# A change to a kernel

A Trainium2 kernel in raw Bass. Each change is traced through the code before it is run; then its result is given, and at the end why.

## The inputs

From the reference program:

~~~python
D_MODEL = 1024
BATCH = 1
SEQ = 512
DEPTH = 1
CHUNK = 64
D_MIX = D_MODEL
D_A = D_MIX // 2
D_B = D_MIX - D_A
H_A = 8
DH_A = D_A // H_A
H_B = 8
DH_B = D_B // H_B
SGU_BLOCK = 128
Q_BLOCK = 128
D_FF = 2816
N_SUB = 3
OFF_Z_A = 0
OFF_Q = 2 * D_A
OFF_K = OFF_Q + D_B
OFF_V = OFF_K + D_B
OFF_F = OFF_V + D_B
N_IN = OFF_F + H_B
EPS = 1e-6
NEG_INF = -1e30
_first_inputs = first_inputs
_narrow_inputs = first_inputs
D_MIX_2 = D_MODEL
D_RWKV = D_MIX_2 // 2
D_CONV = D_MIX_2 - D_RWKV
HEAD_SIZE = 64
N_HEADS = D_RWKV // HEAD_SIZE
LORA_W = 64
LORA_A = 64
LORA_G = 128
CONV_WIDTH = 31
D_SHIFT = 3 * D_RWKV + LORA_W + LORA_A + LORA_G
D_IN = D_SHIFT + 2 * D_CONV
RMS_EPS = 1e-6
GN_EPS = 64e-5
LN_EPS = 1e-5
DECAY_SCALE = math.exp(-0.5)
_first_inputs_2 = second_inputs
_narrow_inputs_2 = second_inputs
DEPTH_3 = 2
ROPE_THETA = 10000.0
A_HEADS = D_MODEL // 128
A_HEAD_DIM = 64
D_A_3 = A_HEADS * A_HEAD_DIM
IDX_HEADS = 8
IDX_DIM = 32
TOPK_MAX = 256
B_HEADS = D_MODEL // 256
def setup_inputs(seed=0):
    out = dict(first_inputs(seed))
    for name, value in second_inputs(seed + 1).items():
        if name != "x":
            out[name + "_2"] = value
    for name, value in third_inputs(seed + 2).items():
        if name != "x":
            out[name + "_3"] = value
    return out
def setup_inputs(seed=0):
    import zlib
    import numpy as np
    out = dict(_drawn_inputs(seed))
    spreads = {}
    factors = {'ffn1_norm_post_2': 2.754,
     'g_mix_3': 8.0,
     'lam_q1_3': 8.0,
     'lam_k1_3': 8.0,
     'lam_q2_3': 8.0,
     'lam_k2_3': 8.0,
     'g_subln_3': 25.296,
     'g_ffn_3': 8.0,
     'g_final_3': 8.881}
    for name, (base, spread) in spreads.items():
        noise = np.random.default_rng([zlib.crc32(name.encode()), seed]).standard_normal(out[name].shape)
        drawn = base * np.exp(spread * noise) if base else spread * noise
        out[name] = jnp.asarray(drawn.astype(out[name].dtype))
    for name, factor in factors.items():
        out[name] = (out[name] * factor).astype(out[name].dtype)
    return out
~~~

## The kernel

This version passes the check below. Parts that the changes do not touch are left out, as marked.

~~~python
from contextlib import ExitStack
import numpy as np
import concourse.bass as bass
from concourse import mybir
F32 = mybir.dt.float32
F32R = mybir.dt.float32r
BF16 = mybir.dt.bfloat16
ACT = mybir.ActivationFunctionType
ALU = mybir.AluOpType
AX = mybir.AxisListType.X
P = 128
S = 512
D = 1024
KD = D // P
# ... lines 15 to 25 left out
ORDER = [4, 5, 6, 7, 0, 1, 2, 3]
EPS = 1e-6
BIG = 1.0e30
# ... lines 29 to 33 left out
    def add(self, name, k=1):
        self.n[name] = self.n.get(name, 0) + k
        return self.n[name]
class Chain:
    def __init__(self, eng, sem):
        self.eng, self.sem, self.n = eng, sem, 0
    def __call__(self, ins):
        self.n += 1
        ins.then_inc(self.sem, 1)
        self.eng.wait_ge(self.sem, self.n)
    def mark(self, ins):
        self.n += 1
        ins.then_inc(self.sem, 1)
# ... lines 47 to 63 left out
def whole_plan():
    return dict(ada=True, final="g_final", subs=[
# ... lines 66 to 76 left out
def build_program(nc, T, plan):
# ... lines 78 to 81 left out
    with ctx:
# ... lines 83 to 86 left out
        A = sb("A", [P, KF, S])
# ... lines 88 to 93 left out
        ONES = sb("ONES", [P, P])
        PV = sb("PV", [P, T["pv"].shape[1]])
# ... lines 96 to 101 left out
        with nc.sbuf_tensor("HH", [P, KD, S], F32R) as HH, nc.sbuf_tensor("HL", [P, KD, S], F32R) as HL, \
# ... lines 103 to 105 left out
        Y, SQ = A[:, 0:KD, :], A[:, KD:2 * KD, :]
        PS = [ctx.enter_context(nc.psum_tensor(f"PS{b}", [P, S], F32)) for b in range(8)]
        cols, cn = T["cols"], T["cncols"]
        sems = {}
        def sem(name):
            if name not in sems:
                sems[name] = ctx.enter_context(nc.semaphore(name))
            return sems[name]
        def col(name, m, n=1):
            for what, at in (("shift", 0), ("pre", KD), ("post", 2 * KD)):
                if name.startswith(what) and name[len(what):].isdigit():
                    c = int(name[len(what):]) * 3 * KD + at + m
                    return CV[:, c:c + n]
            return PV[:, cols[name] + m:cols[name] + m + n]
        def const(name, n=P, rows=slice(0, P)):
            return CN[rows, cn[name]:cn[name] + n]
        EPS_COL = PV[:, cols["eps"]:cols["eps"] + 1]
        raw_loaded = [sem("raw_loaded0"), sem("raw_loaded1")]
# ... lines 124 to 130 stand in the diff
        sq_added = sem("sq_added")
        sq_done, stat_done, ln_done = sem("sq_done"), sem("stat_done"), sem("ln_done")
        r0_done, r_done = sem("r0_done"), sem("r_done")
        y_evac, x_done, t_ready = sem("y_evac"), sem("x_done"), sem("t_ready")
        hh_done, hl_done, out_done = sem("hh_done"), sem("hl_done"), sem("out_done")
        silu_done, act_ready = sem("silu_done"), sem("act_ready")
        gate_scaled, up_scaled = sem("gate_scaled"), sem("up_scaled")
        ah_done, al_done = sem("ah_done"), sem("al_done")
        stored = sem("stored")
        N_PARAMS = 2 * 16
        def ada_raw(a):
            n = a % ADA_SLOTS
# ... lines 143 to 148 stand in the diff
            else:
                n = a - ADA_FIRST
                eng.wait_ge(ada_loaded[n % ADA_SLOTS], 16 * (n // ADA_SLOTS + 1) + 16 // ADA_SLOTS * i)
        def out_wait(eng, t, sub, j):
            if sub["kind"] == "ffn":
                if j < KD - 1:
                    eng.wait_ge(out_done, t("out") + j + 1)
                else:
                    eng.wait_ge(w_used, t("w"))
            elif j % 2 == 0:
                eng.wait_ge(out_done, t("out") + j // 2 + 1)
            else:
                eng.wait_ge(w_used, t("w") - 3 + j // 2)
        def post_copies(s):
            return (4, 5, 6) if plan["ada"] and s == 0 else (4, 5)
        def deferred(s):
            return 0 < s < len(plan["subs"]) and plan["subs"][s]["kind"] == "ffn" and plan["subs"][s]["shift"] is None
# ... lines 166 to 179 left out
        IDB, MKC, MKB = (sb(n, [P, P], BF16) for n in ("IDB", "MKC", "MKB"))
# ... lines 181 to 207 left out
        def turn_plan(pairs, beside):
# ... lines 209 to 214 left out
            last = {n: max(x for x, y in enumerate(turns) if y[1] == n) for n in range(len(pairs))}
            return slots, turns, last
        def turn_bank(t, slots, key):
            return PS[TURN_BANKS[(t("slots") + slots.index(key)) % 2]]
        def pe_attention(pe, t, pairs, before_scores=lambda n: None, before_turns=lambda: None, beside={}, add=None,
# ... lines 220 to 226 left out
            def additions(pair, x, i):
                added = pair["added"](x, i)
                for a, (left, right, c0) in enumerate(added):
                    last = nc.tensor.matmul(score_bank(x, i)[:, c0:c0 + right.shape[-1]], left, right, start=False,
                                            stop=a == len(added) - 1)
# ... lines 232 to 255 left out
            def free_bank(key):
                s = slots.index(key)
# ... lines 258 to 262 left out
            def turn(n, k):
# ... lines 264 to 276 left out
                released.append((pt_evac, e0 + turns.index(("turn", n, k)) + 1))
            def attend(n):
# ... lines 279 to 286 left out
                for a, b in enumerate((0, 1, 3, 2)):
                    if b in needs:
                        pe.wait_ge(pt_evac, e0 + turns.index(("turn", n, needs[b])) + 1)
# ... lines 290 to 311 left out
        def act_attention(act, t, pairs, beside={}, between=lambda n: None, after_scores=lambda n: None):
            g0, e0 = t("pairs"), t("turns_done")
            slots, turns, last_turn = turn_plan(pairs, beside)
            def exps(n, part):
# ... lines 316 to 323 left out
                for i in PARTS[part]:
                    for x in range(2):
                        c = STAT_AT[i][x]
                        last = nc.scalar.activation(probs(pair, g, x, i), score_bank(x, i), ACT.Exp,
                                                    bias=ATT[:, g % 2, 1, c:c + 1], scale=pair["scale"],
                                                    accum_out=ATT[:, g % 2, 2, c:c + 1])
                last.then_inc(exp_done, 1)
            def copy_turned(n, k):
                if ("turn", n, k) not in slots:
                    return
                e = e0 + turns.index(("turn", n, k))
# ... lines 335 to 341 left out
                nc.scalar.activation(to, src, ACT.Copy).then_inc(pt_evac, 1)
# ... lines 343 to 355 left out
        def dve_attention(dve, t, pairs, chain, beside={}, between=lambda n: None, meanwhile=lambda n: None, weighed=lambda n: None):
            g0 = t("pairs")
            slots, turns, _ = turn_plan(pairs, beside)
            def maxima(n, part):
# ... lines 360 to 368 left out
                nc.vector.tensor_scalar(ATT[:, g % 2, 1, PART_STATS[part]], ATT[:, g % 2, 0, PART_STATS[part]], -pair["scale"],
# ... lines 370 to 418 left out
        def pe_token_unit(pe, t, h, w, u, banks, free=lambda i: None, order=range(NT)):
            h["unit_arrives"](w + u)
            wh, wl = (x[:, (w + u) % 2, :].rearrange("p (k c) -> p k c", k=4) for x in (WH, WL))
            for n, i in enumerate(order):
# ... lines 423 to 433 left out
        def act_token_blocks(act, t, used, evacuate, order=range(NT)):
            tokens = t.add("tokens", TOKEN_BLOCKS) - TOKEN_BLOCKS
            for n, i in enumerate(order):
# ... lines 437 to 454 left out
        def pairs_fox():
            def pair(m):
                def added(x, i):
# ... lines 458 to 460 left out
                return dict(two=True, q=lambda i: Q1[:, m, i * P:(i + 1) * P], k=lambda w: K1[:, m, 0:w], added=added, scale=1.0,
                            v=lambda x, k: VA1[:, k, (2 * m + x) * 64:(2 * m + x + 1) * 64], dest=YB1[:, m, :], minus=None, p=PB1)
            return [pair(m) for m in range(4)]
        def pool_mix1(pool):
            if plan["ada"]:
# ... lines 466 to 471 left out
        def pe_mix1(pe, t, sub, h):
# ... lines 473 to 510 left out
            def sums_before(n):
                if n == 0:
                    pe.wait_ge(r_done, t("norms"))
                if n == 3:
                    h["norm"](4, bank=PS[1], part=(0, 1))
            pe_attention(pe, t, pairs_fox(), before_attend=sums_before, after_first=lambda: h["norm"](4, bank=PS[BANK_O]))
            h["norm"](4, bank=PS[1], part=(2, 3))
            t.add("w", 11)
        def act_mix1(act, t, sub, h):
# ... lines 520 to 523 left out
            chain(nc.scalar.activation(F1, PS[0][0:8, :], ACT.Identity, bias=PV[0:8, cols["fox_b"]:cols["fox_b"] + 1]))
# ... lines 525 to 537 left out
            for n in (5, 6):
                done(n)
                for c in range(2):
                    m = 2 * (n - 5) + c
                    nc.scalar.activation(Q1[:, m, :], PS[(9 + m) % 8][:], ACT.Copy, scale=0.125).then_inc(proj_evac, 1)
                split(w + n + 2)
                if n == 5:
# ... lines 545 to 547 left out
                    nc.scalar.activation(ST1[:, :, 8], ST1[:, :, 8], ACT.Exp, scale=-0.5).then_inc(ln_r0, 1)
                    chain(nc.scalar.activation(F2, F2, ACT.Exp, scale=-1.0))
                    nc.scalar.activation(F2, F2, ACT.Ln, bias=1.0).then_inc(lf_done, 1)
            for n in (7, 8):
                done(n)
                for c in range(2):
                    m = 2 * (n - 7) + c
                    nc.scalar.activation(K1[:, m, :], PS[(13 + m) % 8][:], ACT.Copy).then_inc(proj_evac, 1)
# ... lines 556 to 558 left out
            for m in range(4):
                act.wait_ge(ya_ready, m + 1)
                nc.scalar.activation(SQ[:, m, :], YA1[:, m, :], ACT.Square).then_inc(sq_done, 1)
            act_token_blocks(act, t, w + 11, lambda i: nc.scalar.activation(
                VA1[:, i, :], PS[(17 + i) % 8][:], ACT.Copy).then_inc(proj_evac, 1), (3, 0, 1, 2))
            t.add("w", 11)
            split(w + 12)
            def square(m):
                act.wait_ge(pv_evac, m + 1)
                nc.scalar.activation(SQ[:, m, :], YB1[:, m, :], ACT.Square).then_inc(sq_done, 1)
# ... lines 569 to 658 left out
        SC_AT = {1: 0, 2: 256, 3: 640}
# ... lines 660 to 677 left out
        MARK = -3.0e38
# ... lines 679 to 688 left out
        DOTS_AFTER = {x: DOTS[3 * n:3 * n + 3] for n, x in enumerate(SLOTS3)}
# ... lines 690 to 693 left out
        def turns_of(u):
            return [(n, r) for n, r in enumerate(ROPED) if r[0] == u]
# ... lines 696 to 699 left out
        BANK3 = {key: 6 + n % 2 for n, key in enumerate(AUX3)}
# ... lines 701 to 706 left out
        def pair_diff(hd):
            return dict(two=False, q=lambda i: QB3[:, hd, i * P:(i + 1) * P], k=lambda w: KB3[:, hd, 0:w],
                        added=lambda x, i: [(IDB[:], MKB[:], i * P)], scale=0.125, v=lambda x, k: VB3[:, k, hd * P:(hd + 1) * P],
                        dest=OB3[:, hd, :], minus=LAM[:, 7:8], p=PB3, floor=FLOOR[:, :, hd])
        def pair_dsa(m):
            return dict(two=True, q=lambda i: QA3[:, m, i * P:(i + 1) * P], k=lambda w: KA3[:, m, 0:w],
                        added=lambda x, i: [(IDB[:], MK3[:, SC_AT[i]:SC_AT[i] + (i + 1) * P] if i else MKB[:], 0)],
                        scale=0.125, v=lambda x, k: VA3[:, k, (2 * m + x) * 64:(2 * m + x + 1) * 64],
# ... lines 715 to 720 left out
        def pool_mix3(pool, name):
# ... lines 722 to 728 left out
            for n, (_, c, size, to) in enumerate(ROPED):
# ... lines 730 to 736 left out
        def pe_mix3(pe, t, sub, h):
# ... lines 738 to 745 left out
            def aux(key):
                n = AUX3.index(key)
                if n >= 2:
                    kind, before = AUX3[n - 2]
                    if kind == "dots":
                        pe.wait_ge(dots_read, dots0 + DOTS.index(before) + 1)
# ... lines 752 to 786 left out
            nc.tensor.matmul(aux(("lambda", 0))[:, 0:2], ONES[:], LAM[:, 0:2], start=True, stop=True).then_inc(lam_sum, 1)
# ... lines 788 to 813 left out
            def sums_of_squares(bank, _):
                pe.wait_ge(sub_squared, t.add("sub", 4))
                for j in range(4):
                    nc.tensor.matmul(bank[32 * j:32 * j + 32, :], ONES[:, 0:32], SQ[:, j, :], start=True, stop=False)
# ... lines 818 to 836 left out
        def act_mix3(act, t, sub, h):
            w, split, turns0, dots0 = t("w"), h["split"], t("turns"), t("dots")
            def read_dots(u, c):
                for i, hd in DOTS_AFTER.get((u, c), []):
                    n = dots0 + DOTS.index((i, hd)) + 1
# ... lines 842 to 844 left out
                    nc.scalar.activation(SG[:, n % 2, 0:(i + 1) * P], PS[BANK3["dots", (i, hd)]][:, 0:(i + 1) * P],
                                         ACT.Relu, scale=float(32 ** -0.5)).then_inc(dots_read, 1)
            def token_blocks(u):
                act_token_blocks(act, t, w + u + 1, lambda i: nc.scalar.activation(
                    TOKENS3[u][0][:, i, :], PS[bank3(PROJ3[u][i])][:], ACT.Copy).then_inc(proj_evac, 1))
            for u in range(U3 - 1):
# ... lines 851 to 859 left out
                for c, j in enumerate(PROJ3[u]):
                    ps = PS[bank3(j)]
                    if u == 0 and c == 1:
                        ins = nc.scalar.activation(IW3, ps[0:8, :], ACT.Copy, scale=float(8 ** -0.5))
                    else:
                        n = [(r[0], r[1]) for r in ROPED].index((u, c))
                        if turns0 + n >= 3:
                            act.wait_ge(roped, turns0 + n - 2)
                        ins = nc.scalar.activation(TURN3[n % 3], ps[:], ACT.Copy)
                    ins.then_inc(proj_evac, 1)
# ... lines 870 to 872 left out
                if u == 1:
                    act.wait_ge(iw_turned, t.add("iw"))
                    nc.scalar.activation(W3[:].rearrange("p i h -> p (i h)"), PS[BANK3["weights", 0]][:, 0:8 * NT], ACT.Copy)\
# ... lines 876 to 880 left out
            def sub_square(j):
                act.wait_ge(pv_evac, g0 + j + 1)
                nc.scalar.activation(SQ[:, j, :], OB3[:, j, :], ACT.Square).then_inc(sub_squared, 1)
# ... lines 884 to 886 left out
            def last_block(i):
                nc.scalar.activation(VB3[:, i, :], PS[bank3(PROJ3[13][i])][:], ACT.Copy).then_inc(proj_evac, 1)
            def beside_scores(n):
# ... lines 890 to 892 left out
                if n == 7:
                    act.wait_ge(sub_read, t.add("sub_read"))
                    h["chain"](nc.scalar.activation(R0[:], V[:], ACT.Ln))
                    nc.scalar.activation(R0[:], R0[:], ACT.Exp, scale=-0.5).then_inc(sub_r0, 1)
# ... lines 897 to 918 left out
        def dve_mix3(dve, t, sub, h):
# ... lines 920 to 922 left out
            lam = cols[f"lam{layer}"]
            nc.vector.tensor_tensor(LAM[:, 0:2], PV[:, lam:lam + 2], PV[:, lam + 2:lam + 4], ALU.mult).then_inc(lam_in, 1)
# ... lines 925 to 936 left out
            def weigh(i, hd):
                n = dots0 + DOTS.index((i, hd)) + 1
                dve.wait_ge(dots_read, n)
                relu, weight = SG[:, n % 2, 0:(i + 1) * P], W3[:, i, hd:hd + 1]
                if hd == 0:
                    ins = nc.vector.tensor_scalar(scores(i), relu, weight, None, ALU.mult)
                else:
                    ins = nc.vector.scalar_tensor_tensor(scores(i), relu, weight, scores(i), ALU.mult, ALU.add)
                ins.then_inc(weighed, 1)
# ... lines 946 to 948 left out
            def take(i, n):
                chain(nc.vector.max(M8[:], scores(i)))
                chain(nc.vector.match_replace(scores(i), M8[:], scores(i), MARK))
                if n == TOPK // 8 - 1:
                    ins = nc.vector.tensor_scalar(MK3[:, SC_AT[i]:SC_AT[i] + (i + 1) * P], scores(i), MARK / 2, -BIG,
                                                  ALU.is_gt, ALU.mult)
                    if i == 3:
                        ins.then_inc(keys_taken, 1)
# ... lines 957 to 1048 left out
        act_steps = [("low rank",)] + [("sig d", m) for m in range(4)] + [("sig a", m) for m in range(4)] \
            + [("kk raw",), ("kk sq",), ("kk r0",), ("t2",), ("rkb",), ("inverse",), ("decays",)] + [("bonus", m) for m in range(4)]
        dve_steps = [("cols",)] + [("sums", m) for m in range(4)] + [("kk v",), ("kk root",), ("k2",), ("rk",), ("kk",)] \
# ... lines 1052 to 1105 left out
        step_at = {e: {k: n + 1 for n, k in enumerate(x)} for e, x in (("pe", pe_steps), ("act", act_steps), ("dve", dve_steps))}
        def stepper(eng, name):
            order = {"pe": pe_steps, "act": act_steps, "dve": dve_steps}[name]
            at = [0]
            def raise_(ins, *key, landed=True):
                assert order[at[0]] == key, (order[at[0]], key)
                at[0] += 1
                ins.then_inc(step_sem[name], 1)
# ... lines 1114 to 1143 left out
        def pe_mix2(pe, t, sub, h):
# ... lines 1145 to 1148 left out
            for u in range(U2):
# ... lines 1150 to 1164 left out
                elif u == 7:
                    after("act", "kk sq")
# ... lines 1167 to 1198 left out
        def pe_pairs(pe, raise_, after):
            mm = nc.tensor.matmul
            def products(m, a):
# ... lines 1202 to 1210 left out
                for b in range(2):
                    for n in range(NT):
                        for c, to in enumerate(CHUNK_ROWS):
                            tk = slice(n * P + c * CH, n * P + (c + 1) * CH)
                            for par, ro in enumerate(CHUNK_ROWS):
# ... lines 1216 to 1257 left out
            def read_queries(m):
# ... lines 1259 to 1263 left out
                for n in range(NT):
                    for par, to in enumerate(CHUNK_ROWS):
                        for c, rows in enumerate(CHUNK_ROWS):
                            last = mm(tile(fill(c)[to, :], n), tz(par, n, 0, rows), au(m, par, 2, n, rows), start=True, stop=True)
                raise_(last, "r", m)
            def local_values(m):
                for n in range(NT):
                    for part in range(2):
                        for par, to in enumerate(CHUNK_ROWS):
                            for c, rows in enumerate(CHUNK_ROWS):
# ... lines 1274 to 1276 left out
            def merges(m):
                after("act", "yl", m)
                for n in range(NT):
                    for x in range(3):
                        for par, to in enumerate(CHUNK_ROWS):
                            for c, rows in enumerate(CHUNK_ROWS):
# ... lines 1283 to 1368 left out
            for m in range(4):
                last = mm(PS[6][:], ONES[:], C2[:, m, :], start=m == 0, stop=m == 3)
# ... lines 1371 to 1378 left out
            for m in range(4):
                last = mm(PS[6][:], ONES[:], SQC2[:, m, :], start=m == 0, stop=m == 3)
# ... lines 1381 to 1398 left out
        def act_mix2(act, t, sub, h):
# ... lines 1400 to 1403 left out
            def evacuate(u):
                for c in range(2):
                    q = 2 * (u - 4) + c
                    ac(chunk_of(q), PS[unit_banks(u)[c]][:], ACT.Copy, scale=OM2[:, mu_of(q):mu_of(q) + 1]).then_inc(proj_evac, 1)
            for u in range(U2):
# ... lines 1409 to 1416 left out
                if u == 4:
                    after("dve", "cols")
# ... lines 1419 to 1427 left out
                elif u == 6:
# ... lines 1429 to 1432 left out
                    for m in range(4):
                        act.wait_ge(shifted, 3 + m)
                        last = ac(KK2[:, m, :], K2[:, m, :], ACT.Copy, scale=col("k_k", m))
                    raise_(last, "kk raw")
# ... lines 1437 to 1439 left out
                    raise_(last, "kk sq")
                elif u == 7:
                    after("dve", "kk v")
                    h["chain"](ac(R0[:], R[:], ACT.Ln))
                    raise_(ac(R0[:], R0[:], ACT.Exp, scale=-0.5), "kk r0", landed=False)
                    after("pe", "kk")
                    for m in range(4):
                        last = ac(TMP2[m], B2[:, m, :], ACT.Identity, scale=col("k_a", m), bias=OM2[:, 14 + m:15 + m])
                    raise_(last, "t2", landed=False)
                    for m in range(4):
                        last = ac(RKB2[:, m * P:(m + 1) * P], const("blocks"), ACT.Copy, scale=col("r_k", m))
                    raise_(last, "rkb", landed=False)
                    raise_(ac(INV2, DEC2, ACT.Exp, scale=DECAY), "inverse")
                    raise_(ac(DEC2, DEC2, ACT.Exp, scale=-DECAY), "decays", landed=False)
                elif u == 9:
                    for m in range(4):
                        after("pe", "bonus", m)
                        raise_(ac(BV2[m], PS[BONUS_BANK[m]][:], ACT.Copy), "bonus", m, landed=False)
            split(w + U2 + 1)
            t.add("w", U2)
            def take(to, src, *key):
                raise_(ac(to, src, ACT.Copy), *key, landed=False)
            def chunks(x, c):
                return x.rearrange("p (n c t) -> p n c t", c=2, t=CH)[:, :, c, :]
            def local_values(m):
                after("dve", "r", m)
                for c in range(2):
                    last = ac(chunks(V2[:, m, :], c), fill(c)[:, 4 * CH:8 * CH].rearrange("p (n t) -> p n t", t=CH), ACT.Copy)
                raise_(last, "yl", m, landed=False)
            def merges(m):
                after("pe", "mg", m)
                for c, dest in enumerate((B2, KK2)):
                    last = ac(dest[:, m, :], fill(c)[:], ACT.Copy)
# ... lines 1473 to 1495 left out
            def root(key):
# ... lines 1497 to 1499 left out
                raise_(ac(r0, r0, ACT.Exp, scale=-0.5), "root", key)
# ... lines 1501 to 1517 left out
        def dve_mix2(dve, t, sub, h):
# ... lines 1519 to 1523 left out
            raise_(v.tensor_scalar(OM2[:, 0:14], col("mu", 0, 14), -1.0, 1.0, ALU.mult, ALU.add), "cols")
# ... lines 1525 to 1562 left out
            for u in range(U2):
# ... lines 1564 to 1582 left out
                elif u == 8:
# ... lines 1584 to 1587 left out
                    after("act", "kk raw")
# ... lines 1589 to 1752 left out
        def pool_mixers(pool):
            for n, sub in enumerate(s for s in plan["subs"] if s["kind"] != "ffn"):
# ... lines 1755 to 1764 left out
        for sub_ in plan["subs"]:
            starts[sub_["name"]] = (n_sub_w, n_sub_hl + KD)
            n_sub_w += sum(c for _, c in sub_["units"])
# ... lines 1768 to 1771 left out
        def _(sp):
            sp.dma_start(PV[:], T["pv"]).then_inc(params, 16)
            sp.dma_start(ONES[:], T["ones"]).then_inc(params, 16)
            if plan["ada"]:
                for a in range(ADA_FIRST):
                    sp.dma_start(ada_raw(a), T["ada"][a]).then_inc(first_loaded[a], 16)
# ... lines 1778 to 1800 left out
        def _(pool):
            if plan["ada"]:
                def load_ada(a, i=0):
                    pool.wait_ge(ada_used, a - ADA_SLOTS + 1 + i)
                    src = T["ada"][bass.ds(a + i, 1), :, :].rearrange("o p n -> (o p) n")
# ... lines 1806 to 1812 left out
        def _(pe):
# ... lines 1814 to 1834 left out
                    last.then_inc(w_used, 1)
                    return
                for c in range(2):
                    for k in range(KD):
                        last = block(c, k)
                    if c == 1:
                        last.then_inc(w_used, 1)
                    between(c)
            def norm(n=KD, src=None, order=None, weights=None, bank=None, part=None):
                e = t("norms") if part and part[0] else t.add("norms")
                src = SQ if src is None else src
                bank = PS[4 + e % 2] if bank is None else bank
                for j in part or range(n):
                    pe.wait_ge(sq_done, t.add("sq"))
                    if j == 0 and e >= 2:
                        pe.wait_ge(r_done, e - 1)
                    m = order[j] if order else j
                    last = nc.tensor.matmul(bank[:], ONES[:] if weights is None else weights,
# ... lines 1853 to 1858 stand in the diff
                pe.wait_ge(sq_added, t.add("added"))
                nc.tensor.matmul(PS[4 + e % 2][:], ONES[:], SQ[:, ORDER[0], :], start=True, stop=False)
                pe.wait_ge(sq_done, t("sq"))
                nc.tensor.matmul(PS[4 + e % 2][:], ONES[:], SQ[:, ORDER[-1], :], start=False, stop=True).then_inc(stat_done, 1)
            def rest_added():
                e = t("norms")
                pe.wait_ge(sq_added, t.add("added"))
                nc.tensor.matmul(PS[4 + e % 2][:], ONES[:], SQ[:, 4, :], start=False, stop=False)
                pe.wait_ge(sq_done, t.add("sq", 4))
                nc.tensor.matmul(PS[4 + e % 2][:], ONES[:], SQ[:, 7, :], start=False, stop=True).then_inc(stat_done, 1)
            def keep_clock(n):
                for _ in range(n):
                    nc.tensor.matmul(PS[4 + (t("norms") + 1) % 2][:], ONES[:], CN[:, 0:S], start=True, stop=True)
            def ada(a, i=0):
                raw = ada_unit(a)
                for c in range(2):
                    out = PS[6][:, bass.ds(2 * a + c + 2 * i, 1)]
                    if a < ADA_FIRST and c == 0:
                        ada_arrives(pe, a)
                        for k in range(KD):
                            nc.tensor.matmul(out, raw[:, c, k, :], PV[:, cols["silu_c"] + k:cols["silu_c"] + k + 1],
                                             start=k == 0, stop=k == KD - 1)
                    else:
                        if a < ADA_FIRST or c == 0:
                            pe.wait_ge(ada_summed, a + 1 + i)
                        last = nc.tensor.matmul(out, raw[:, c, 0, :], ONES[:, 0:1], start=True, stop=True)
                last.then_inc(ada_used, 1)
            def entry(w, s):
# ... lines 1887 to 1890 left out
                for n, k in enumerate(entry_order(s)):
# ... lines 1892 to 1897 left out
                    if post and n == 3:
                        norm(part=range(4))
# ... lines 1900 to 1903 left out
            def ffn(sub, s):
                w, base = t("w"), t("act_ready")
                with_ada = plan["ada"] and s == 0
                def gate_up(u, i=0):
# ... lines 1908 to 1911 left out
                    if with_ada and 2 <= u < KF - 4:
                        ada(ADA_FIRST + u - 2, i)
                    elif with_ada and u >= KF - 4:
                        for a in ADA_LATE[u - KF + 4]:
                            ada(a - 2)
# ... lines 1917 to 1929 left out
                def down(u, i=0):
# ... lines 1931 to 1934 left out
                    for m in ORDER:
                        if u == 0 and m == 0:
                            pe.wait_ge(act_ready, t("act_ready"))
                        if u == 0 and m == 6 and with_ada:
                            for a in range(ADA - ADA_SLOTS - 2, ADA - ADA_SLOTS):
                                ada(a)
# ... lines 1941 to 1956 left out
            def out_projection(order):
                w = t("w")
                t.add("hl", KD)
                for u in range(4):
# ... lines 1961 to 1963 left out
                    if u == 0:
                        pairs.sort(key=lambda x: order.index(x[1]))
                    for c, k in pairs:
                        m = ORDER[2 * u + c]
                        if u == 0 and c == 0:
                            pe.wait_ge(hl_done, t("hl") - KD + order.index(k) + 1)
# ... lines 1970 to 1973 left out
                t.add("w", 4)
            def ada_columns(a):
                raw, out = ada_unit(a), PS[6][:, 2 * a:2 * a + 1]
                ada_arrives(pe, a)
                for k in range(KD):
                    nc.tensor.matmul(out, raw[:, 0, k, :], PV[:, cols["silu_c"] + k:cols["silu_c"] + k + 1],
                                     start=k == 0, stop=k == KD - 1)
            def ada_summed_columns(a):
                pe.wait_ge(ada_summed, a + 1)
                nc.tensor.matmul(PS[6][:, 2 * a + 1:2 * a + 2], ada_unit(a)[:, 1, 0, :], ONES[:, 0:1], start=True, stop=True)\
                    .then_inc(ada_used, 1)
            pe.wait_ge(params, N_PARAMS)
            if plan["ada"]:
                for _ in range(16):
                    nc.tensor.matmul(PS[7][:, 0:P], ONES[:], ONES[:], start=True, stop=True)
                pe.wait_ge(sc_ready, 1)
                ada_columns(0)
# ... lines 1991 to 2003 stand in the diff
                if sub["kind"] == "ffn":
                    ffn(sub, s)
                    if s == 0:
                        pe.wait_ge(consts_ready, 4)
                else:
                    pe_mixers[sub["kind"]](pe, t, sub, dict(mm3=mm3, blocks=blocks, unit_arrives=unit_arrives,
                                                           project=project, norm=norm, keep_clock=keep_clock))
                    out_projection(K_ORDER.get(sub["kind"], list(range(KD))))
                if sub["post"]:
                    norm_added()
                    keep_clock(8 if deferred(s + 1) else 6)
                    t.add("y_evac", len(post_copies(s)))
                if plan["ada"] and s == 0:
                    pe.wait_ge(y_evac, t("y_evac"))
                    pe.wait_ge(sq_done, t("sq"))
                    for a in range(ADA - ADA_SLOTS, ADA):
                        ada(a)
                if deferred(s + 1):
                    continue
                if plan["final"] or s + 1 < len(plan["subs"]):
                    norm() if sub["post"] else norm_added()
                    if s + 1 < len(plan["subs"]):
                        keep_clock(3)
                        pe.wait_ge(r_done, t("norms"))
                        keep_clock(2)
        @block.scalar
        def _(act):
            t = Tally()
            chain = Chain(act, sem("act_chain"))
            def split(w, i=0):
                if w >= n_w:
                    return
                act.wait_ge(raw_loaded[w % 2], 16 * (w // 2 + 1) + 8 * i)
                if w >= 2:
                    act.wait_ge(w_used, w - 1 + i)
                nc.scalar.activation(WH[:, w % 2, :], RAW[:, w % 2, :], ACT.Copy).then_inc(w_hi, 1)
            def rsqrt(n=KD, bank=None):
                e = t.add("norms")
                act.wait_ge(stat_done, e)
                if e > 1:
                    act.wait_ge(r_done, e - 1)
# ... lines 2045 to 2050 stand in the diff
                for j, m in enumerate(order):
                    if t("x"):
                        act.wait_ge(x_done, t("x") - KD + j + 1)
                    nc.scalar.activation(SQ[:, m, :], X[:, m, :], ACT.Square).then_inc(sq_done, 1)
                following()
                rsqrt()
            def enter(s):
                act.wait_ge(stat_done, t("norms"))
                for n, m in enumerate(entry_order(s)):
                    act.wait_ge(x_done, t("x") - KD + n + 1)
                    nc.scalar.activation(halves(s)[0][:, m, :], X[:, m, :], ACT.Copy, scale=col(plan["subs"][s]["pre"], m)).then_inc(hh_done, 1)
                    nc.scalar.activation(SQ[:, m, :], X[:, m, :], ACT.Square).then_inc(sq_done, 1)
                if not plan["subs"][s - 1]["post"]:
                    split(t("w") + 1)
                rsqrt()
            def high(src, shift=None, given=0, ready=lambda m: None, order=range(KD), part=range(KD)):
                if part[0] == 0:
                    t.add("t", KD - given)
                for m in (order[x] for x in part):
# ... lines 2070 to 2072 left out
                    if shift:
                        ins = nc.scalar.activation(HH[:, m, :], src[:, m, :], ACT.Identity, bias=col(shift, m))
                    else:
                        ins = nc.scalar.activation(HH[:, m, :], src[:, m, :], ACT.Copy)
                    ins.then_inc(hh_done, 1)
            def ffn(sub, s):
# ... lines 2079 to 2088 left out
                def high_act(n, i=0):
                    nc.scalar.activation(AH[:, n % 2, :, :], A[:, bass.ds(2 * n + 2 * i, 2), :], ACT.Copy)\
# ... lines 2091 to 2103 left out
                    split(w + u + 2)
                w = t.add("w", KF)
                t.add("act_ready", KF)
                act.wait_ge(act_ready, t("act_ready"))
                def after_down(u, i=0):
                    act.wait_ge(w_used, w + u + 1 + i)
                    high_act(u + 2, i)
                    split(w + u + 2, i)
                with act.Fori(0, DOWN - 3, 2) as i:
                    after_down(0, i)
                    after_down(1, i)
                after_down(DOWN - 3)
                act.wait_ge(w_used, w + DOWN - 1)
                split(w + DOWN)
                t.add("w", DOWN)
            act.wait_ge(params, N_PARAMS)
            if plan["ada"]:
                sc = PV[:, cols["silu_c"]:cols["silu_c"] + KD]
# ... lines 2122 to 2128 stand in the diff
                if not deferred(s):
                    high(Y, sub["shift"])
                if sub["kind"] == "ffn":
                    ffn(sub, s)
                else:
                    act_mixers[sub["kind"]](act, t, sub, dict(split=split, rsqrt=rsqrt, chain=chain, high=high))
                    w = t("w")
                    for u in range(3):
                        act.wait_ge(w_used, w + u + 1)
                        split(w + u + 2)
                    t.add("w", 4)
                nc.scalar.preload_act_table_set("natural_log_exp_and_others")
                if sub["post"]:
                    act.wait_ge(stat_done, t("norms"))
                    for j, m in enumerate(ORDER):
                        out_wait(act, t, sub, j)
                        nc.scalar.activation(SQ[:, m, :], PS[m][:], ACT.Square).then_inc(sq_done, 1)
# ... lines 2146 to 2148 left out
                if plan["final"] or s + 1 < len(plan["subs"]):
                    if sub["post"]:
                        split(t("w") + 1)
                        enter(s + 1) if deferred(s + 1) else norm_in(range(KD))
                    else:
                        if deferred(s + 1):
                            enter(s + 1)
                        else:
                            norm_in(ORDER, lambda: split(t("w") + 1))
        @block.vector
        def _(dve):
# ... lines 2160 to 2167 left out
            def rsqrt(n=KD, bank=None):
                e = t.add("norms")
# ... lines 2170 to 2176 left out
            def low(src, shift=None, order=range(KD)):
                def one(m):
                    dve.wait_ge(hh_done, hh0 + list(order).index(m) + 1)
# ... lines 2180 to 2193 left out
            def norm_in(gain, shift, summed=False):
                if not summed:
                    rsqrt()
                lo = low(Y, shift) if gain != plan["final"] else None
                for m in range(KD):
                    nc.vector.scalar_tensor_tensor(Y[:, m, :], X[:, m, :], col(gain, m), R[:], ALU.mult, ALU.mult)\
                        .then_inc(t_ready, 1)
                    if lo and m >= 1:
                        lo(m - 1)
                if lo:
                    lo(KD - 1)
            def ffn(sub, s):
                w, base = t("w"), t("silu")
                scaled = t.add("scaled", KF) - KF if deferred(s) else 0
                def scale(u, i=0):
# ... lines 2209 to 2225 left out
                with_ada = plan["ada"] and s == 0
                def step(u, i=0):
                    if deferred(s):
                        scale(u, i)
# ... lines 2230 to 2234 left out
                    if with_ada and u < KF - 4:
                        ada_sums(ADA_FIRST + u, i)
                    elif with_ada:
                        for a in ADA_LATE[u - KF + 4]:
                            ada_sums(a)
# ... lines 2240 to 2258 left out
                if with_ada:
                    for u in range(DOWN - 3):
                        after_down(u)
                        if u < ADA_SLOTS:
                            ada_sums(ADA - ADA_SLOTS + u)
                else:
                    with dve.Fori(0, DOWN - 3, 2) as i:
                        after_down(0, i)
                        after_down(1, i)
                after_down(DOWN - 3)
                split(w + DOWN)
                t.add("w", DOWN)
                t.add("ah", DOWN)
            def add_squares(j):
                if j < 1:
                    return
                dve.wait_ge(sq_done, t("sq") + j + 1)
                first = SQ[:, ORDER[0], :]
                ins = nc.vector.tensor_tensor(first, first, SQ[:, ORDER[j], :], ALU.add)
                if j < KD - 2:
# ... lines 2279 to 2285 stand in the diff
                if a < ADA_FIRST:
                    x, by = raw[:, 1, :, :], silu_c.to_broadcast([P, KD, P])
                else:
# ... lines 2289 to 2295 stand in the diff
                bank = PS[6][:, a:b]
                nc.vector.tensor_tensor(CV[:, a:b], bank, PV[:, cols["b_ada"] + a:cols["b_ada"] + b], ALU.add)\
                    .then_inc(cv_read, 1)
                dve.wait_ge(cv_read, t.add("cv"))
                for v in range(a // KD, -(-b // KD)):
                    c0, c1 = max(a, v * KD), min(b, (v + 1) * KD)
                    sub, what, m = v // 3, v % 3, c0 - v * KD
                    if what == 0:
                        continue
                    name, factor = ("npre", 1.0) if what == 1 else ("npost", 0.5 if sub != 1 else 1.0)
                    g = PV[:, cols[f"{name}{sub}"] + m:cols[f"{name}{sub}"] + m + c1 - c0]
                    cv = CV[:, c0:c1]
                    chain(nc.vector.scalar_tensor_tensor(cv, cv, 1.0, g, ALU.add, ALU.mult))
                    if factor != 1.0:
                        chain(nc.vector.tensor_scalar(cv, cv, factor, None, ALU.mult))
            dve.wait_ge(params, N_PARAMS)
            t.add("sq", KD)
# ... lines 2313 to 2319 stand in the diff
                dve.wait_ge(ada_used, ADA_FIRST)
                modulation(0, 2 * ADA_FIRST)
            norm_in(plan["subs"][0]["pre"], plan["subs"][0]["shift"], summed=True)
            dve.wait_ge(cn_loaded, 16)
            for to, name in ((IDB, "ident"), (MKC, "causal"), (MKB, "chunked")):
                nc.vector.tensor_copy(to[:], const(name)).then_inc(consts_ready, 1)
            nc.vector.tensor_copy(PICK[:], const("pick", 8)).then_inc(consts_ready, 1)
            half = PV[:, cols["ffn1_post_half"]:cols["ffn1_post_half"] + 2 * KD]
            chain(nc.vector.tensor_scalar(half, half, 0.5, None, ALU.mult))
            split(1)
            for s, sub in enumerate(plan["subs"]):
                if sub["kind"] == "ffn":
                    ffn(sub, s)
                else:
                    dve_mixers[sub["kind"]](dve, t, sub, dict(split=split, rsqrt=rsqrt, chain=chain, low=low))
                    w = t("w")
                    for u in range(3):
                        split(w + u + 2)
                    t.add("w", 4)
                t.add("x", KD)
                t.add("sq", KD if sub["kind"] == "mix1" else 0)
                more = plan["final"] or s + 1 < len(plan["subs"])
                if sub["post"]:
                    copied = post_copies(s)
                    for j, m in enumerate(ORDER[:-1]):
                        dve.wait_ge(sq_done, t("sq") + j + 1)
# ... lines 2346 to 2348 left out
                    t.add("sq", KD)
# ... lines 2350 to 2368 left out
                    if lo:
                        lo(KD - 1)
                        split(t("w") + 1)
                        dve.wait_ge(sq_done, t("sq") + 7)
                        chain(nc.vector.tensor_tensor(SQ[:, 4, :], SQ[:, 4, :], SQ[:, 5, :], ALU.add))
                        nc.vector.tensor_tensor(SQ[:, 4, :], SQ[:, 4, :], SQ[:, 6, :], ALU.add).then_inc(sq_added, 1)
                    t.add("sq", KD)
                else:
                    lo = enter(s + 1) if deferred(s + 1) else None
                    for j, m in enumerate(ORDER):
# ... lines 2379 to 2388 left out
                    if more:
                        t.add("sq", KD)
                out_passed(t, sub)
                dve.wait_ge(x_done, t("x"))
                if plan["ada"] and s == 0:
                    dve.wait_ge(ada_used, ADA)
                    modulation(2 * (ADA - ADA_SLOTS), VECTORS * KD)
                if s + 1 < len(plan["subs"]):
# ... lines 2397 to 2400 left out
                    norm_in(plan["subs"][s + 1]["pre"], plan["subs"][s + 1]["shift"])
                elif plan["final"]:
                    norm_in(plan["final"], None)
# ... lines 2404 to 2513 left out
def vectors(a):
    v = {"eps": np.full(P, EPS, np.float32), "c": a["c"][0], "silu_c": np.zeros(D, np.float32), "b_ada": a["b_ada"][0]}
# ... lines 2516 to 2530 left out
def laid_out(a, plan):
    v = vectors(a)
    cols, at = {}, 0
    for name, x in v.items():
        cols[name] = at
# ... lines 2536 to 2547 left out
    if plan["ada"]:
        arrays["ada"] = np.ascontiguousarray(channel_units(a["w_ada"][0]))
    arrays.update(more_arrays(a, plan))
    return arrays, cols, cncols
def launch_parts(a, plan, nc):
    arrays, cols, cncols = laid_out(a, plan)
    T = {n: nc.dram_tensor("in_" + n, x.shape, mybir.dt.from_np(x.dtype), kind="ExternalInput").ap()
         for n, x in arrays.items()}
    T["out"] = nc.dram_tensor("out_x", (D, S), F32, kind="ExternalOutput").ap()
    kinds = [s["kind"] for s in plan["subs"]]
    n = len(kinds)
    T["cols"], T["cncols"] = cols, cncols
    whole = sum(k == "mix1" or k != "ffn" or sub["shift"] is not None for k, sub in zip(kinds, plan["subs"]))
# ... lines 2561 to 2571 left out
~~~

## The check

Each version is built for the chip and then run in the instruction-level simulator with its race detector on. The run must end, and the outputs must be finite and agree with the reference within bounds. A version can fail by a data race, a semaphore race, a deadlock, NaN or inf, wrong values, a read of memory that it has not written, or a refusal by the build. The simulator fills memory that was never written with NaN and refuses most reads of bytes that still belong to an earlier tile. The race detector takes semaphore waits and drains, with what follows from them, as order. Queue order serves between TensorE's matmuls and transposes, except in the row-tile case below; on another engine it does not order a compute instruction's write after an earlier compute instruction's read, whatever the distance. It also counts as data races, when nothing orders them, two engines on one PSUM bank and 32-partition quadrant, reads included; two matmuls from different row tiles of one tiling mode into one bank and quadrant; and two Pool instructions in which different Q7 cores both read or both write the same 16 partitions, the cores being counted from each operand's start partition. A wait on an engine's compute instruction covers its earlier compute instructions. Most reads of SBUF or PSUM bytes last written under another tensor's name are refused, padding included.

## Change 1, to the kernel above

~~~diff
--- before.py
+++ after.py
@@ -124,7 +124,8 @@
         ada_loaded = [sem(f"ada_loaded{n}") for n in range(ADA_SLOTS)]
         first_loaded = [sem(f"first_loaded{n}") for n in range(ADA_FIRST)]
         x_loaded, cn_loaded = sem("x_loaded"), sem("cn_loaded")
-        ada_scaled, ada_summed = sem("ada_scaled"), sem("ada_summed")
+        ada_scaled, ada_summed, ada_scaled_act, ada_halved_act = (
+            sem(n) for n in ("ada_scaled", "ada_summed", "ada_scaled_act", "ada_halved_act"))
         w_hi, w_lo, w_used = sem("w_hi"), sem("w_lo"), sem("w_used")
         ada_used, cv_read, cv_ready, sc_ready = sem("ada_used"), sem("cv_read"), sem("cv_ready"), sem("sc_ready")
         params = sem("params")
@@ -143,6 +144,7 @@
             return (G if ADA_FIRST > a >= ADA_SLOTS else E)[:, 4 * n:4 * n + 4, :].rearrange("p a b -> p (a b)")
         def ada_unit(a):
             return ada_raw(a).rearrange("p (o k c) -> p o k c", o=2, c=P)
+        ADA_BY_ACT = (3, 4, 5)
         def ada_arrives(eng, a, i=0):
             if a < ADA_FIRST:
                 eng.wait_ge(first_loaded[a], 16)
@@ -1853,6 +1855,13 @@
                                             src[:, m, :], start=j == 0, stop=j == n - 1)
                 if j == n - 1:
                     last.then_inc(stat_done, 1)
+            def input_norm():
+                e = t.add("norms")
+                t.add("sq", KD)
+                pe.wait_ge(sq_added, t.add("added"))
+                for j in range(2):
+                    last = nc.tensor.matmul(PS[4 + e % 2][:], ONES[:], SQ[:, j, :], start=j == 0, stop=j == 1)
+                last.then_inc(stat_done, 1)
             def norm_added():
                 e = t.add("norms")
                 t.add("sq", KD)
@@ -1991,13 +2000,15 @@
                 ada_columns(1)
                 ada_summed_columns(0)
                 ada_summed_columns(1)
-            norm()
-            if plan["ada"]:
                 for a in range(2, ADA_FIRST):
                     ada_columns(a)
                     if a > 2:
                         ada_summed_columns(a - 1)
+                    if a == 3:
+                        input_norm()
                 ada_summed_columns(ADA_FIRST - 1)
+            else:
+                input_norm()
             for s, sub in enumerate(plan["subs"]):
                 if plan["ada"] and s == 0:
                     pe.wait_ge(cv_read, 1)
@@ -2045,6 +2056,13 @@
                 nc.scalar.activation(R0[:], (PS[4 + e % 2] if bank is None else bank)[:], ACT.Ln, bias=EPS_COL, scale=1.0 / (n * P)).then_inc(ln_done, 1)
                 act.wait_ge(ln_done, e)
                 nc.scalar.activation(R0[:], R0[:], ACT.Exp, scale=-0.5).then_inc(r0_done, 1)
+            def ada_products(n, a):
+                raw = ada_unit(a)
+                ada_arrives(act, a)
+                for k in range(KD):
+                    c = cols["silu_c"] + k
+                    ins = nc.scalar.activation(raw[:, 1, k, :], raw[:, 1, k, :], ACT.Copy, scale=PV[:, c:c + 1])
+                ins.then_inc(ada_scaled_act, 1)
             def norm_in(order, following=lambda: None):
                 if t("norms"):
                     act.wait_ge(stat_done, t("norms"))
@@ -2122,7 +2140,7 @@
                 nc.scalar.activation(sc, PV[:, cols["c"]:cols["c"] + KD], ACT.Silu).then_inc(sc_ready, 1)
             nc.scalar.preload_act_table_set("natural_log_exp_and_others")
             act.wait_ge(x_loaded, 16)
-            norm_in(range(KD))
+            norm_in(range(KD), lambda: [ada_products(n, a) for n, a in enumerate(ADA_BY_ACT) if plan["ada"]])
             split(0)
             split(1)
             for s, sub in enumerate(plan["subs"]):
@@ -2279,7 +2297,20 @@
                     chain(ins)
                 else:
                     ins.then_inc(sq_added, 1)
+            def input_squares():
+                dve.wait_ge(sq_done, KD)
+                chain(nc.vector.tensor_tensor(SQ[:, 0:4, :], SQ[:, 0:4, :], SQ[:, 4:8, :], ALU.add))
+                nc.vector.tensor_tensor(SQ[:, 0:2, :], SQ[:, 0:2, :], SQ[:, 2:4, :], ALU.add).then_inc(sq_added, 1)
+            def ada_sums_of_act(a):
+                x, n = ada_unit(a)[:, 1, :, :], ADA_BY_ACT.index(a)
+                dve.wait_ge(ada_scaled_act, n + 1)
+                nc.vector.tensor_tensor(x[:, 0:4, :], x[:, 0:4, :], x[:, 4:8, :], ALU.add).then_inc(ada_halved_act, 1)
+                dve.wait_ge(ada_halved_act, 2 * n + 1)
+                nc.vector.tensor_tensor(x[:, 0:2, :], x[:, 0:2, :], x[:, 2:4, :], ALU.add).then_inc(ada_halved_act, 1)
+                dve.wait_ge(ada_halved_act, 2 * n + 2)
+                nc.vector.tensor_tensor(x[:, 0:1, :], x[:, 0:1, :], x[:, 1:2, :], ALU.add).then_inc(ada_summed, 1)
             def ada_sums(a, i=0):
+                before = 3 * (a - sum(x < a for x in ADA_BY_ACT))
                 raw = ada_unit(a)
                 silu_c = PV[:, cols["silu_c"]:cols["silu_c"] + KD].unsqueeze(2)
                 ada_arrives(dve, a, i)
@@ -2289,7 +2320,7 @@
                     x, by = raw, silu_c.unsqueeze(1).to_broadcast([P, 2, KD, P])
                 nc.vector.tensor_tensor(x, x, by, ALU.mult).then_inc(ada_scaled, 1)
                 for n, half in enumerate((4, 2, 1)):
-                    dve.wait_ge(ada_scaled, 3 * a + n + 1 + 3 * i)
+                    dve.wait_ge(ada_scaled, before + n + 1 + 3 * i)
                     nc.vector.tensor_tensor(x[..., 0:half, :], x[..., 0:half, :], x[..., half:2 * half, :], ALU.add)\
                         .then_inc(ada_summed if half == 1 else ada_scaled, 1)
             def modulation(a, b):
@@ -2313,7 +2344,14 @@
             if plan["ada"]:
                 dve.wait_ge(sc_ready, 1)
                 for a in range(ADA_FIRST):
-                    ada_sums(a)
+                    if a == 3:
+                        input_squares()
+                    if a in ADA_BY_ACT:
+                        ada_sums_of_act(a)
+                    else:
+                        ada_sums(a)
+            else:
+                input_squares()
             rsqrt()
             split(0)
             if plan["ada"]:
~~~

### Trace

1. The hunks, in order.
 - Semaphores: `ada_scaled_act` and `ada_halved_act` are added.
 - `ADA_BY_ACT = (3, 4, 5)` names three modulation units.
 - PE `input_norm`: two matmuls over `SQ[:, 0:2]` into `PS[4 + e % 2]`, a wait on `sq_added`, an increment of `stat_done`.
 - PE prologue: the norm moves to after unit 3's columns; an else branch covers the case without ada.
 - ACT `ada_products`: in-place scaling of `raw[:, 1, k, :]` by silu columns of `PV`.
 - ACT `norm_in` receives the products as `following`.
 - DVE: `input_squares`, `ada_sums_of_act`, and `before` in `ada_sums`.
 - DVE wait: `3 * a` becomes `before`.
 - DVE prologue: a branch per unit, with `input_squares` before unit 3.

2. Can the new prologue stop?
 - PE runs columns 0, columns 1, sums 0, sums 1, columns 2, columns 3, sum 2, then `input_norm`.
 - DVE runs `ada_sums` for 0, 1, 2, then `input_squares`, which waits for `sq_done` 8.
 - ACT gives those eight increments in `norm_in` with no PE wait, since `t("norms")` and `t("x")` are zero. It then calls `following()`, which waits only on `first_loaded[3..5]`, and after that `rsqrt()` waits for `stat_done` 1.
 - PE's sum 2 wants `ada_summed` 3, which DVE gives before the squares. `input_norm` wants `sq_added` 1, which `input_squares` gives.
 - DVE then waits for `ada_scaled_act` 1, 2, 3, which ACT gives without needing the norm. No cycle appears.

3. Counts of `sq_added`. PE takes `t.add("added")` = 1 in `input_norm`, so the next `norm_added` or `rest_added` asks for 2. DVE gives 1 from `input_squares` and the next from `add_squares` at j = 6 or from the deferred path. Both the ada and the else branch contain the pair, so the shift is even. `sq` still advances by KD on PE, matching the old `norm()`; DVE's `t.add("sq", KD)` is retained. The removed per-chunk PE waits are replaced by ACT to DVE (`sq_done` 8) to PE (`sq_added`).

4. Values of the square sum. The first add leaves k and k+4 together in chunks 0 to 3, and `chain` waits for its landing. The second folds chunks 2, 3 into 0, 1. The matmuls add chunks 0 and 1 with start at j = 0 and stop at j = 1, so all eight squares count once. `e` is 1, bank 5, where ACT's `rsqrt` also reads with e = 1. The ada columns use bank 6, so neither the accumulation bits nor a reader of bank 5 are disturbed. `cv` reads of bank 6 still wait for `ada_used`, `ADA_FIRST`.

5. Reuse of SQ. DVE's last read of chunks 2 and 3 is followed by `sq_added`, the PE matmuls, `stat_done`, ACT's `rsqrt`, `r0_done` and DVE's `rsqrt`. Later FFN writes into A come beyond that path. A write after read on DVE thus rests on waits and not on its queue.

6. `ada_halved_act` by hand.
 - n = 0: increment to 1, wait 1, increment to 2, wait 2, then `ada_summed`.
 - n = 1: increments to 3 and 4, waits 3 and 4.
 - n = 2: increments to 5 and 6, waits 5 and 6.
 - The slices halve 8, 4, 2, 1, and the result is `raw[:, 1, 0, :]`, the slice `ada_summed_columns` reads. `ada_summed` still rises in unit order, all from DVE.

7. `ada_scaled` by hand. A normal `ada_sums` gives three increments: the multiply, half 4, half 2. Units 0, 1, 2 use `before` 0, 3, 6. Unit 6 has `before` = 3 * (6 - 3) = 9, exactly the nine increments so far. A loop adds `3 * i` as before. This takes `ADA_FIRST` to be at least 6; its definition is left out. The E/G slot choice, with units past `ADA_SLOTS` going to G, fits such a value, but it is not printed.

8. Do ACT's writes collide with PE? `ada_columns` reads `raw[:, 0, k, :]`, ACT writes `raw[:, 1, k, :]`; the layout `(o k c)` makes these disjoint. ACT waits for the load itself. The increment sits on k = 7, and a wait on it covers the earlier seven. The refill DMA waits on `ada_used`, which PE gives after `ada_summed`, which follows DVE's reads and so ACT's writes.

9. Operand legality. The ACT copy takes `PV[:, c:c + 1]`, a [P, 1] scale, on SBUF; other lines use Copy with `scale=col(...)`. Copy is in every table set per the Trainium skill's ScalarE page, so the preloaded set serves. The DVE adds have both inputs in SBUF from partition 0, so they share a start quadrant. No buffer is added, only two semaphores.

10. Who wrote the scale that ACT reads? The Silu activation writes `sc` in `PV` and increments `sc_ready`; PE and DVE wait on it, ACT does not. Does ACT read its own result without order?
 - Between them stand the table preload, the wait on `x_loaded`, eight Square activations of 512 columns each, and the wait on `first_loaded[3]`. None of those waits depends on Silu in the printed code.
 - This is a read after a write on one queue, not a write after a read. The Trainium skill's VectorE page measures a stale scale for ScalarE when nothing stands between, and says one intervening DVE op removes the effect for DVE. The skill's PSUM page states that ScalarE's queue is strict FIFO.
 - The ScalarE page puts a drain into the cost of a table load, and the preload changes the set after Silu. By value the silu columns are long landed.
 - The detector's rule excludes queue order for a write after an earlier read at any distance; this access has the opposite direction and is at least eight instructions away. Whether queue order counts for it is not fully settled by the rule. This remains the one exposed access.

11. WAR in the products themselves: each k reads and writes its own 128 columns within one instruction; no other ACT instruction touches them before. ACT never rewrites `PV`'s silu columns. With no ada the list is empty, so no unit is touched.

12. Weighing: counts, banks, sums and reuse all close. The riskiest new access is ACT's read of silu_c in `ada_products`, closed by the preload's drain and the eight Squares between rather than by a semaphore wait. If it fails, a data race on `PV` would be the form. The forecast is that the version passes, with that reservation.

Verdict before the run: it passes the check (chance of passing: 66 in 100).

### Result

The version failed with a data race.

~~~text
RaceCondition: Single-core race (core 0)
READ(PV) without proper synchronization with prior op WRITE(PV) which is Activation instruction #1, but this READ is only synchronized with Activation instructions through #0.
Prior Instruction I-12741 : ACT Activation wait:S[params]>=32 out=[dt.float32@PV_set+9:[[422, 128], [1, 8]]] in=[dt.float32@PV_set+1:[[422, 128], [1, 8]], 0, 1, 0] func=ActivationFunctionType.Silu  update:S[sc_ready]++1
Current Instruction I-12753 : ACT Activation wait:S[first_loaded3]>=16 out=[dt.float32@E_set+7168:[[8192, 128], [1, 128]]] in=[dt.float32@E_set+7168:[[8192, 128], [1, 128]], 0, dt.float32@PV_set+9:[[422, 128], [1, 1]], 0] func=ActivationFunctionType.Copy 
~~~

## Trying a fix

Step 10 named this access. The message's prior write is Silu, Activation #1, filling `PV` columns 9 to 16 and raising `sc_ready`; its read is unit 3's first Copy, scaled by column 9 behind `first_loaded3` alone. The repair makes ACT itself wait on `sc_ready`.

~~~diff
--- before.py
+++ after.py
@@ -2059,4 +2059,5 @@
             def ada_products(n, a):
                 raw = ada_unit(a)
+                act.wait_ge(sc_ready, 1)
                 ada_arrives(act, a)
                 for k in range(KD):
~~~

The wait puts Silu's completion before all eight scaled copies of units 3, 4 and 5. Silu gives the one printed increment of `sc_ready`, earlier on the same queue, so the count of 1 cannot block and no other count moves. The wait stands only where modulation exists. A second fault could still lie in the later handovers through `ada_scaled_act`, `ada_halved_act` or the reuse of `SQ`, but each of these has its own wait. Chance of passing: 88 in 100.

The patched version passed the check.

The run confirms that a wait on `sc_ready` closes the reported race and that no second fault shows in the check; the patched version was not run on a chip. The patch cures the fault: Silu's completion is now ordered before the scaled copies. All of the change is kept. Only the wait for unit 3 is needed; those for units 4 and 5 repeat it. No other printed place needs mending.

## Why change 1 failed

The deciding rule is in the check's description: semaphore waits and drains, with what follows from them, give order, while queue order serves only between TensorE instructions, apart from row tiles. Before the change DVE scaled units 3, 4 and 5, after its own `dve.wait_ge(sc_ready, 1)`; moving the products to ACT left that wait behind.

Harm on a chip is not shown by these runs. The Trainium skill's VectorE page measures a stale `scale` where a ScalarE accumulator output feeds the next op with no semaphore between, and names a semaphore and one intervening DVE op among the cures. With a table preload and eight Squares between, stale data looks unlikely here; the wait orders the read without resting on that distance.

The trace in hindsight. Step 10 went wrong. It found the exact pair and saw that "None of those waits depends on Silu in the printed code", yet left the race open because "this access has the opposite direction". It took the clause about a write after an earlier read as the limit of the rule. Distance and likely landing supply neither a semaphore wait nor a drain.

Step 12 then called the access "closed by the preload's drain and the eight Squares". The drain on the ScalarE page belongs to the cost of a table load; the printed code holds no drain instruction there, and the run shows that the detector found no order. The same ACT code prints `act.wait_ge(ln_done, e)` between two of its own dependent activations.

To carry over. When work moves onto the engine that produced one of its operands, look for a wait or a drain that orders the producer's completion before the new consumer, scalar operands included. The wait may be on the producer's own semaphore, or on something ordered after its completion. Outside TensorE, intervening instructions alone are not order for this race detector.
